# A change to a kernel

A Trainium2 kernel in raw Bass. Each change is traced through the code before it is run; then its result is given, and at the end why.

## The inputs

From the reference program:

~~~python
D_MODEL = 1024
BATCH = 1
SEQ = 512
DEPTH = 1
POOL_WINDOWS = (2, 4, 8, 16)
POOL_GROUPS = len(POOL_WINDOWS)
POOL_GROUP_DIM = D_MODEL // 16
POOL_WIDTH = POOL_GROUPS * POOL_GROUP_DIM
ATTN_PATTERNS = ((128, 1), (512, 4), (2048, 16))
N_ATTN_GROUPS = len(ATTN_PATTERNS)
HEAD_DIM = 64
HEADS_PER_GROUP = 4
N_ATTN_HEADS = N_ATTN_GROUPS * HEADS_PER_GROUP
ATTN_WIDTH = N_ATTN_HEADS * HEAD_DIM
ATTN_OUT_WIDTH = HEADS_PER_GROUP * HEAD_DIM
ROPE_THETA = 10000.0
BLOCK = 128
N_BRANCHES = 2
IN_WIDTH = POOL_WIDTH + 3 * ATTN_WIDTH + N_BRANCHES * D_MODEL
D_FF = ((8 * D_MODEL // 3 + 255) // 256) * 256
N_MOD = 9
EPS = 1e-6
DEPTH_2 = 2
N_MIXERS = 2
N_CONV_LAYERS = (DEPTH_2 + N_MIXERS - 1) // N_MIXERS
N_ATTN_LAYERS = DEPTH_2 // N_MIXERS
CONV_WIDTH = 3
N_HEADS = 16
KV_LATENT = 128
N_IDX_HEADS = 8
IDX_DIM = 64
TOPK_MAX = 256
Q_BLOCK = 128
ATTN_IN_WIDTH = N_HEADS * KV_LATENT + KV_LATENT + N_IDX_HEADS * IDX_DIM + IDX_DIM + N_IDX_HEADS
N_BUCKETS = 32
def setup_inputs(seed=0):
    out = dict(first_inputs(seed))
    for name, value in second_inputs(seed + 1).items():
        if name != "x":
            out[name + "_2"] = value
    return out
def setup_inputs(seed=0):
    import zlib
    import numpy as np
    out = dict(_drawn_inputs(seed))
    spreads = {}
    factors = {'g_norm_ffn1': 4.297,
     'g_norm_mix': 4.205,
     'pool_scale': 2.729,
     'g_norm_ffn2': 4.483,
     'kv_norm_g_2': 8.0,
     'kidx_ln_g_2': 8.0,
     'kidx_ln_b_2': 8.0,
     'router_bg_2': 6.78,
     'router_be_2': 8.0}
    for name, (base, spread) in spreads.items():
        noise = np.random.default_rng([zlib.crc32(name.encode()), seed]).standard_normal(out[name].shape)
        drawn = base * np.exp(spread * noise) if base else spread * noise
        out[name] = __import__('jax').numpy.asarray(drawn.astype(out[name].dtype))
    for name, factor in factors.items():
        out[name] = (out[name] * factor).astype(out[name].dtype)
    return out
~~~

## The kernel

This version passes the check below. Parts that the changes do not touch are left out, as marked.

~~~python
from contextlib import ExitStack
import numpy as np
import concourse.bass as bass
from concourse import mybir
F32 = mybir.dt.float32
I32 = mybir.dt.int32
U32 = mybir.dt.uint32
F32R = mybir.dt.float32r
ALU = mybir.AluOpType
ACT = mybir.ActivationFunctionType
AXX = mybir.AxisListType.X
P = 128
SEQ = 512
D = 1024
KT = D // P
# ... lines 16 to 88 left out
        for half in range(2):
# ... lines 90 to 102 left out
        self.eng, self.sem, self.n = eng, sem, 0
# ... lines 104 to 108 left out
def build(nc, A, out):
    with ExitStack() as ctx:
# ... lines 111 to 113 left out
        def sem(name):
            if name not in _sems:
                _sems[name] = ctx.enter_context(nc.semaphore(name))
            return _sems[name]
        H = sb("H", [P, KT, SEQ])
        HT = H[:].rearrange("p k s -> p (k s)").rearrange("p (t d) -> p t d", t=TT)
        with nc.sbuf_tensor("U", [P, KT, SEQ], F32) as U:
            pass
        SEL = sb("picked", [P, TT, PAIRS], F32R)
# ... lines 123 to 155 left out
        before = keep[:, CC["before"]:CC["before"] + P]
        counting = keep[:, CC["count"]:CC["count"] + 2 * MAX_TURNS]
        lane = keep[:, CC["lane"]:CC["lane"] + P]
        invf = keep[:, CC["invf"]:CC["invf"] + 1]
        fold = keep[:, CC["fold"]:CC["fold"] + 32]
        turn_sign = keep[:, CC["turn"]:CC["turn"] + 1]
        def area(at, *shape):
            n = int(np.prod(shape))
            assert at + n <= 28544, (at, shape)
            v = arena[:, at:at + n]
            if len(shape) == 2:
                v = v.rearrange("p (a b) -> p a b", a=shape[0])
            if len(shape) == 3:
                v = v.rearrange("p (a b c) -> p a b c", a=shape[0], b=shape[1])
            return v
        def rounded(at, a, b):
            assert at + a * b <= 28544
            return parts[:, at:at + a * b].rearrange("p (a b) -> p a b", a=a)
        def col(name, i=0):
            return par[:, PC[name] + i:PC[name] + i + 1]
        spread = nc.dram_tensor("bias_spread", [P, HEADS2, 640], F32, kind="Internal").ap()
        scratch = nc.dram_tensor("bias_rows", [HEADS2, 640], F32, kind="Internal").ap()
        lnrows = nc.dram_tensor("ln_rows", [8, D], F32, kind="Internal").ap()
        xtok = area(0, TT, D)
        G = area(0, FT, SEQ)
        AC = area(11264, 2, 2, 256)
        AROW = area(11264, 2, 512)
        CZ = area(8192, KT, 32)
        UP = (rounded(12288, KT, SEQ), rounded(16384, KT, SEQ))
        UP_MIX = (rounded(4096, KT, SEQ), rounded(9728, KT, SEQ))
        WHI = rounded(20480, WBUF, CHUNK)
        STAGE = [SEL[:, h:h + 2].rearrange("p t d -> p (t d)").rearrange("p (k s) -> p k s", k=4) for h in (0, 2)]
        UM = (ring_low[:, 4:6].rearrange("p r c -> p (r c)").rearrange("p (k s) -> p k s", k=KT),
              SEL[:].rearrange("p t d -> p (t d)").rearrange("p (k s) -> p k s", k=KT))
        UQ = (ring_low[:, 0:2].rearrange("p r c -> p (r c)").rearrange("p (k s) -> p k s", k=KT), UM[1])
        WHM = rounded(14432, 3, CHUNK)
        WHG = rounded(20576, 1, CHUNK)
        WHO = rounded(22624, 1, CHUNK)
        WHQ = rounded(2048, 3, CHUNK)
        Q = area(0, 6, SEQ)
        K = area(3072, 6, SEQ)
        MG = area(0, KT, SEQ)
        V = area(6144, 3, TT, 256)
        S1 = area(9216, 4, 768)
        PT1 = area(12288, 2, 768)
        PB = area(9216, 2, 528)
        PS2 = area(10272, 2, 528)
        PS4 = area(11328, 2, 528)
        PRC = area(12384, 2, SEQ)
        PD = area(13408, 2, SEQ)
        GT = area(14432, 16, SEQ)
        cosT = area(22624, SEQ)
        sinT = area(23136, SEQ)
        band = area(23648, CLASSES, SEQ)
        mod4 = area(25696, P)
        wpool = area(25952, 2, P)
        YA = area(26208, 2, SEQ)
        YP = area(27232, 2, SEQ)
        RT = area(26208, 2, SEQ)
        RT2 = area(9216, SEQ)
        TB = area(26624, 3, SEQ)
        posi = arena[:, 26624:26624 + SEQ].bitcast(I32)
# ... lines 218 to 221 left out
        BC = area(3080, KT, SEQ)
        XTH = rounded(0, TT, D)
        XTL = rounded(12288, KT, SEQ)
        OH = rounded(20480, TT, P)
        OH32 = OH.bitcast(F32)
        EQ = area(20992, 2, TT, P)
        BEFORE = rounded(21504, 1, P)[:, 0]
        ONES = rounded(21632, 1, P)[:, 0]
# ... lines 230 to 232 left out
        EAZ = rounded(23552 + 832, 7, 64)
        EA = EAZ[:, 3:7]
        NUMBER = rounded(21760, 1, EXPERTS)[:, 0]
        YH = rounded(23552, 2, 512)
        YL = rounded(24576, 2, 512)
        XG = area(25600, D)
        OHT = rounded(26624, 1, SEQ)[:, 0]
# ... lines 240 to 354 left out
        for j in range(4):
            for which, at in enumerate((1024, 2048, 0)):
                stream_a.append((tall(A["conv_w_in"], at + 256 * j, 256), KT, 256,
                                 ("conv_c", "conv_h", "conv_b")[which], 2 * j + 2))
        outs(stream_a, "conv_out", A["conv_w_out"], KT)
# ... lines 360 to 386 left out
        for which in "ab":
            for n, slot in enumerate(slots[which]):
# ... lines 389 to 398 left out
        for name, which, ns in [
# ... lines 400 to 407 left out
                ("conv_out", "a", range(first["conv_out"], first["conv_out"] + 4)),
# ... lines 409 to 413 left out
        tiles_at, n_ = {}, 0
        for name, m in (("ffn0", KT), ("ffn0_out", 2 * FT), ("mix", KT), ("mix_out", KT), ("ffn1", KT), ("ffn1_out", 2 * FT),
                        ("conv", KT), ("conv_out", KT), ("dsa_q", TT),
                        ("dsa_out", 2 * HEADS2)):
            tiles_at[name] = n_
# ... lines 419 to 462 left out
        def landed(eng, which, n, more=0):
            eng.wait_ge(sem(f"w_{slots[which][n]}"), 16 * count[which][n] + more)
        ATT = dict(mm=16, s=16, max=16, e=16, ri=16, p=16, tp=8, pt=8, pv=16, y=8)
        OUTS = ("ffn0_out", "mix_out", "ffn1_out", "conv_out", "dsa_out")
        block = ctx.enter_context(nc.Block())
        def first_turn(eng, layer):
            return eng.value_load(plan[0:1, 0:1], min_val=QUADS, max_val=MAX_TURNS) if layer else 0
        def last_turn(eng, layer):
            low = (layer + 1) * QUADS - 1
            return eng.value_load(plan[0:1, 1:2], min_val=low, max_val=(layer + 1) * MAX_TURNS - 1)
        @block.sync
        def _(sp):
            def load(which, n):
                src, nk, cols, _, _ = streams[which][n]
                slot = slots[which][n]
                if isinstance(src, list):
                    for piece, c0, c1 in src:
                        sp.dma_start(wview(slot, nk, cols)[:, :, c0:c1], piece).then_inc(sem(f"w_{slot}"), 16)
                    return
                sp.dma_start(wview(slot, nk, cols), src).then_inc(sem(f"w_{slot}"), 16)
            def rows_of(layer, j, e):
                w = ("exp_w1", "exp_w3", "exp_w2")[j]
                one = A[w][layer, e:e + 1] if isinstance(e, int) else A[w][layer, bass.ds(e, 1)]
                return one.rearrange("a (p k) n -> p (a k) n", p=P)
            def matrix(layer, j, i, e):
                dst = W13[i][:, j].rearrange("p (k n) -> p k n", k=KT) if j < 2 else W2[i]
                sp.dma_start(dst, rows_of(layer, j, e)).then_inc(sem(f"w_e{3 * i + j}"), 16)
            def row_half(layer, i, f, e, ready):
                sp.dma_start(W2[i][:, f], rows_of(layer, 2, e)[:, f]).then_inc(sem(ready), 16)
            def first_rows_whole():
                sp.nop().then_inc(sem("w_first"), 32)
            def ahead(layer, e):
                for j in range(2):
                    sp.dma_start(AHEAD[:, j].rearrange("p (k n) -> p k n", k=KT), rows_of(layer, j, e)).then_inc(sem("w_ahead"), 16)
            for n in range(len(stream_a)):
                if n == 2:
                    sp.dma_start(xtok, A["x"].rearrange("a (t p) d -> p (a t) d", p=P)).then_inc(sem("x_in"), 16)
                if freed["a"][n]:
                    s, v = freed["a"][n]
                    sp.wait_ge(sem(s), v)
                load("a", n)
            for layer in range(2):
                used = last_use["ab"[layer]]
                name = ("conv_out", "dsa_out")[layer]
                sp.wait_ge(*((sem("ffn1_out_used"), 12), (sem("att_max"), ATT["max"] + 64))[layer])
                for j in range(2):
                    matrix(layer, j, 0, 0)
                for slot in range(2, 6):
                    s, v = used[slot]
                    sp.wait_ge(sem(s), v)
                    matrix(layer, slot % 2, slot // 2, slot // 2)
                sp.wait_ge(sem("t_low"), tiles_at[name] + (2 * HEADS2 if layer else KT))
                for j in range(2):
                    matrix(layer, j, 3, 3)
                sp.wait_ge(sem(name + "_used"), 8 if layer else 4)
                for i in range(QUAD):
                    matrix(layer, 2, i, i)
                first_rows_whole()
                sp.wait_ge(sem("resid_tp"), 4 * layer + 4)
                ahead(layer, QUAD)
                sp.wait_ge(sem("moe_plan"), layer + 1)
                def quad(q, ended):
                    for i in range(1, QUAD):
                        for j in range(2):
                            sp.wait_ge(sem("turn_ab"), ended * 2 + (1 + i // 2))
                            matrix(layer, j, i, q * QUAD + i)
                    sp.wait_ge(sem("turn_y"), ended * 2 + 2)
                    whole = QUAD if not isinstance(q, int) else 2
                    for i in range(whole):
                        matrix(layer, 2, i, q * QUAD + i)
                    if whole == QUAD:
                        first_rows_whole()
                        return
                    for f, ready in enumerate(("w_first", None)):
                        for i in range(2, QUAD):
                            row_half(layer, i, f, q * QUAD + i, ready or f"w_e{3 * i + 2}")
                with sp.Fori(1, QUADS - 1) as q:
                    quad(q, sp.value_load(FREED[0:1, bass.ds(q, 1)], min_val=0, max_val=2 * MAX_TURNS - 2))
                    for j in range(2):
                        sp.wait_ge(sem(f"w_e{j}"), q * 16 + 16 * (1 + QUADS * layer))
                    ahead(layer, q * QUAD + QUAD)
                quad(QUADS - 1, sp.value_load(FREED[0:1, QUADS - 1:QUADS], min_val=0, max_val=2 * MAX_TURNS - 2))
                if layer == 0:
                    last = last_turn(sp, 0)
                    for n in range(len(stream_b)):
                        if n < 4:
                            sp.wait_ge(sem("turn_ab"), last * 2 + 2)
                        else:
                            s, v = freed["b"][n]
                            sp.wait_ge(sem(s), v)
                        load("b", n)
            pieces = [(t, slice(0, D)) for t in range(3)] + [(3, slice(0, 512)), (3, slice(512, D))]
            for i, (t, C) in enumerate(pieces):
                sp.wait_ge(sem("final"), i + 1)
                sp.dma_start(out[0, P * t:P * t + P, C], HT[:, t, C]).then_inc(sem("stored"), 16)
            sp.wait_ge(sem("stored"), 80)
        @block.gpsimd
        def _(pool):
# ... lines 561 to 577 left out
            pool.wait_ge(sem("side_out"), 1)
# ... lines 579 to 617 left out
            for layer in range(2):
                pool.wait_ge(sem("moe_plan"), layer + 1)
                with pool.Fori(1, QUADS) as q:
                    ended = pool.value_load(FREED[0:1, bass.ds(q, 1)], min_val=0, max_val=2 * MAX_TURNS - 2)
                    pool.wait_ge(sem("w_ahead"), q * 32 + 32 * (QUADS - 1) * layer)
# ... lines 623 to 625 left out
                if layer:
# ... lines 627 to 630 left out
                else:
# ... lines 632 to 645 left out
                    for i in range(HEADS2, 4 * HEADS2):
                        qb, h = i // HEADS2, i % HEADS2
                        n = (qb + 1) * P
                        if i >= HEADS2 + 3:
                            pool.wait_ge(sem("att_max"), ATT["max"] + i - 2)
# ... lines 651 to 662 left out
        def _(act):
# ... lines 664 to 667 left out
            def evac(dst, src, s):
                A_(dst, src, ACT.Copy).then_inc(sem(s), 1)
# ... lines 670 to 686 left out
            def tile_high(dst, src):
                A_(dst, src, ACT.Copy).then_inc(sem("t_high"), 1)
            def out_high(name, kts, rhs, dst, ready, norm_no=None, staged=False):
                n = 2 * -(-kts // 4)
                for q in range(n):
                    if name == "mix_out" and q == 1:
                        pass
                    elif q or name == "mix_out":
                        weights_high(split_at[name] + q)
                    if (kts > KT or q < n // 2) and (q or not staged):
                        if kts > KT and q >= 2:
                            act.wait_ge(sem(name + "_used"), q - 1)
                        k0 = 4 * (q % (n // 2))
                        for k in range(k0, min(k0 + 4, kts)):
                            if q < n // 2:
                                ready(k)
                            tile_high(dst[0][:, out_slot(name, q) + k - k0], rhs(k))
                    if name == "mix_out" and q == 1:
                        weights_high(split_at[name] + q)
                    if q == n // 2 + 1 and norm_no is not None:
                        squares(norm_no, range(4))
# ... lines 708 to 711 left out
            def norm(i, shift, split=False):
# ... lines 713 to 730 left out
                for k in range(KT):
# ... lines 732 to 734 left out
                    if split:
                        A_(UP[0][:, k], U[:, k], ACT.Identity, bias=shift(k)).then_inc(sem("t_high"), 1)
                        continue
                    A_(U[:, k], U[:, k], ACT.Identity, bias=shift(k)).then_inc(sem("u"), 1)
                    if k:
                        act.wait_ge(sem("u"), k)
                        tile_high(UM[0][:, k - 1], U[:, k - 1])
                if i == 1:
                    act.wait_ge(sem("u"), KT)
                    tile_high(UM[0][:, KT - 1], U[:, KT - 1])
            def ffn(i):
# ... lines 746 to 763 left out
                act.wait_ge(sem("t_low"), tiles_at[f"ffn{i}"] + KT)
                for k in range(4):
                    act.wait_ge(sem("ffn_g"), base + k + 1)
                    tile_high(STAGE[0][:, k], G[:, k])
# ... lines 768 to 772 left out
                out_high(f"ffn{i}_out", FT, lambda k: G[:, k], UP, ready, 1 + 2 * i, True)
# ... lines 774 to 791 left out
                A_(UQ[0][:, :, P * t:P * t + P], U[:, :, P * t:P * t + P], ACT.Copy).then_inc(sem("t_high"), 1)
# ... lines 793 to 913 left out
            evac(LROW[0:64], bank[7][0:64, 64:64 + P], "side_out")
# ... lines 915 to 921 left out
            def halves_swapped(r, src):
                if r >= 2:
                    act.wait_ge(sem("rope"), r - 1)
                for at in range(0, P, 32):
                    A_(bank[4 + r % 2][at:at + 32, :], src[at ^ 32:(at ^ 32) + 32, :], ACT.Copy)
            for m in range(MIX):
                act.wait_ge(sem("mix_tile"), m + 1)
                src = bank[m % 4][:]
                if 6 <= m < 18:
                    halves_swapped(m - 6, bank[m % 4])
                if m < 4:
                    evac(V[:, 0, m], src[:, 0:256], "mix_evac")
                elif m < 6:
                    evac(PB[:, m - 4, 16:528], src, "mix_evac")
                elif m < 12:
                    act.wait_ge(sem("tables"), 2)
                    evac(Q[:, m - 6], src, "mix_evac")
                elif m < 18:
                    evac(K[:, m - 12], src, "mix_evac")
                else:
                    evac(V[:, 1:3, m - 18], src.rearrange("p (g n) -> p g n", g=2), "mix_evac")
# ... lines 943 to 951 left out
            def exponential(p):
                for s in range(2):
                    u = 2 * p + s
                    act.wait_ge(sem("att_max"), u + 1)
# ... lines 956 to 963 left out
                act.wait_ge(sem("att_tp"), p + 1)
                act.wait_ge(sem("att_pv"), 2 * p)
                for s in range(2):
                    st.did(A_(PT1[:, s, 0:512], bank[4 + s][:], ACT.Copy))
                A_(PT1[:, :, 512:768], bank[6][:].rearrange("p (s n) -> p s n", s=2), ACT.Copy).then_inc(sem("att_pt"), 1)
            exponential(0)
            branch_gate(0)
            scaled(0)
            for p in range(1, 8):
                exponential(p)
                branch_gate(2 * p - 1)
                scaled(p)
                turned(p - 1)
                if p < 7:
                    weights_high(split_at["gates"] + p + 1)
                branch_gate(2 * p)
            turned(7)
            branch_gate(15)
            out_high("mix_out", KT, lambda k: MG[:, k], UP_MIX, lambda k: act.wait_ge(sem("merged"), k + 1), 2)
            weights_high(split_at["ffn1"])
            weights_high(split_at["ffn1"] + 1)
            norm(2, lambda k: mod[:, 48 + k:49 + k], True)
            ffn(1)
            for i in range(2):
                weights_high(split_at["conv"] + i)
            norm(3, lambda k: epsc[:, 2:3], True)
# ... lines 990 to 996 stand in the diff
                evac(HT[:, g // 2, 512 * (g % 2):512 * (g % 2) + 512], bank[6 + g % 2][:], "side_out")
            for d in range(KT):
                act.wait_ge(sem("conv_c"), d + 1)
                if d >= 2:
                    act.wait_ge(sem("conv_u"), d - 1)
# ... lines 1002 to 1012 stand in the diff
            weights_high(split_at["dsa_qi"])
            weights_high(split_at["dsa_qi"] + 1)
            weights_high(split_at["dsa_q"])
            act.wait_ge(sem("var"), 1)
            A_(DS[:, 216:224], DS[:, 192:200], ACT.Sqrt).then_inc(sem("sdev"), 1)
            for t in range(4):
                act.wait_ge(sem("qi_mm"), t + 1)
                evac(QI[:, t], bank[t][:], "qi")
                if t == 1:
                    weights_high(split_at["dsa_q"] + 1)
            def query(h):
                act.wait_ge(sem("dsa_q"), h + 1)
                A_(Q2[:, h], query_bank(h)[:], ACT.Copy, scale=-LATENT ** -0.5).then_inc(sem("q2"), 1)
            query(0)
            query(1)
            act.wait_ge(sem("kv_tp"), 1)
            evac(CKVT, bank[6][:], "kvt")
            act.wait_ge(sem("kv_tp"), 2)
            evac(KIT, bank[7][:], "kvt")
            m = 0
            for qb in range(1, TT):
                for h in range(IDX_HEADS):
                    act.wait_ge(sem("idx_mm"), m + 1)
                    if m >= 2:
                        act.wait_ge(sem("idx_acc"), m - 1)
                    A_(IR[:, m % 2, 0:(qb + 1) * P], bank[m % 4][:, 0:(qb + 1) * P], ACT.Relu,
# ... lines 1039 to 1045 left out
            for i in range(len(units) + 3):
                if i < len(units):
                    n = (units[i][0] + 1) * P
                    act.wait_ge(sem("att_max"), ATT["max"] + i + 1)
                    A_(S2[:, i % 4, 0:n], S2[:, i % 4, 0:n], ACT.Exp, scale=-1.0, bias=DS[:, i:i + 1],
                       accum_out=DS[:, 64 + i:65 + i]).then_inc(sem("att_e"), 1)
                if 0 <= i - 1 < len(units):
                    u = i - 1
                    n = (units[u][0] + 1) * P
                    act.wait_ge(sem("att_ri"), ATT["ri"] + u + 1)
                    A_(S2[:, u % 4, 0:n], S2[:, u % 4, 0:n], ACT.Copy, scale=DS[:, 128 + u:129 + u])\
                        .then_inc(sem("att_p"), 1)
                if i >= 3:
                    u = i - 3
                    n = (units[u][0] + 1) * P
                    if u % 2 == 0:
                        act.wait_ge(sem("att_tp"), ATT["tp"] + u + 1)
                        if u >= 8:
                            act.wait_ge(sem("att_pv"), ATT["pv"] + u // 4 - 1)
# ... lines 1065 to 1068 left out
            act.wait_ge(sem("att_tp"), ATT["tp"] + 64)
            out_high("dsa_out", HEADS2, lambda k: Q2[:, k], UP,
                     lambda k: act.wait_ge(sem("att_y"), ATT["y"] + 13 + k // 4))
# ... lines 1072 to 1074 left out
        def _(dve):
# ... lines 1076 to 1124 left out
            def tile_low(m, pair, at, src):
                dve.wait_ge(sem("t_high"), m + 1)
                TTn(pair[1][:, at], src, pair[0][:, at].bitcast(F32), ALU.subtract).then_inc(sem("t_low"), 1)
            def out_low(name, kts, rhs, pair, first_half, presum=None, idle={}, half_at=None, staged=False):
                n = 2 * -(-kts // 4)
                m = tiles_at[name]
                for q in range(n):
                    if q in idle:
                        idle[q]()
                    if q == (half_at or n // 2 + 1):
                        first_half()
                    if q:
                        weights_low(split_at[name] + q)
                    if name != "mix_out" and (kts > KT or q < n // 2):
                        k0 = 4 * (q % (n // 2))
                        for k in range(k0, min(k0 + 4, kts)):
                            if q or not (staged or name == "dsa_out"):
                                tile_low(m, pair, out_slot(name, q) + k - k0, rhs(k))
                            m += 1
                    if presum is not None and q == min(n // 2 + 2, n - 1):
                        dve.wait_ge(sem("squares"), 8 * presum - 4)
                        st.did(TTn(U[:, 0], U[:, 0], U[:, 1], ALU.add))
                        st.did(TTn(U[:, 2], U[:, 2], U[:, 3], ALU.add))
                        st.wait()
                        TTn(U[:, 0], U[:, 0], U[:, 2], ALU.add).then_inc(sem("presum"), 1)
# ... lines 1150 to 1154 left out
            def norm(i, gain, parts_of=None, shift=None):
                roots(i)
                dve.wait_ge(sem("rstd"), i + 1)
                def rest(k):
                    dve.wait_ge(sem("t_high"), tiles_at[parts_of] + k + 1)
                    high_part = UP[0][:, k].bitcast(F32)
                    if shift is None:
                        i = TTn(UP[1][:, k], U[:, k], high_part, ALU.subtract)
                    else:
                        i = STT(out=UP[1][:, k], in0=U[:, k], scalar=shift(k), in1=high_part,
# ... lines 1165 to 1173 left out
            def ffn(i):
# ... lines 1175 to 1189 left out
                def pair(c, it, s_next):
                    n = 3 if c in (0, 10) else 2
                    for s in range(2):
# ... lines 1193 to 1198 left out
                        if c == 10 and s == 0:
                            for k in range(4):
                                tile_low(tiles_at[f"ffn{i}_out"] + k, STAGE, k, G[:, k])
# ... lines 1202 to 1224 left out
                out_low(f"ffn{i}_out", FT, lambda k: G[:, k], UP,
                        lambda: gated_add(f"ffn{i}_out", 6, 16 * i, 0), 1 + 2 * i,
                        {4: modulation} if i else {2: angles, 4: modulation}, staged=True)
# ... lines 1228 to 1238 left out
            def deep_add(j, t, half, src):
                n = 4 * j + (4 + t if half else t) + 1
                h = HT[:, t, 512 * half:512 * half + 512]
                STT(out=h, in0=h, scalar=ALPHA, in1=src, op0=ALU.mult, op1=ALU.add).then_inc(sem("ht"), 1)
# ... lines 1243 to 1356 left out
            for k in range(KT):
                dve.wait_ge(sem("t_high"), tiles_at["ffn0"] + k + 1)
                STT(out=UP[1][:, k], in0=U[:, k], scalar=mod[:, k:k + 1], in1=UP[0][:, k].bitcast(F32),
# ... lines 1360 to 1365 left out
            for k in range(KT):
# ... lines 1367 to 1370 left out
                tile_low(tiles_at["mix"] + k, UM, k, U[:, k])
# ... lines 1372 to 1389 left out
            def masked(p):
# ... lines 1391 to 1404 left out
                for s in range(2):
# ... lines 1406 to 1408 left out
                    nc.vector.tensor_reduce(small[:, u:u + 1], S1[:, u % 4], AXX, ALU.max, negate=True)\
                        .then_inc(sem("att_max"), 1)
# ... lines 1411 to 1431 left out
            for d in range(KT):
# ... lines 1433 to 1437 left out
                st.wait()
                TTn(MG[:, d], MG[:, d], RT2[:], ALU.add).then_inc(sem("merged"), 1)
                if d == 1:
                    weights_low(split_at["mix_out"])
                if d:
                    tile_low(tiles_at["mix_out"] + d - 1, UP_MIX, d - 1, MG[:, d - 1])
            tile_low(tiles_at["mix_out"] + KT - 1, UP_MIX, KT - 1, MG[:, KT - 1])
            out_low("mix_out", KT, lambda k: MG[:, k], UP_MIX, lambda: gated_add("mix_out", 2, 8, 0), 2)
            weights_low(split_at["ffn1"])
            gated_add("mix_out", 2, 8, 1)
            weights_low(split_at["ffn1"] + 1)
            norm(2, lambda k: gains[:, 16 + k:17 + k], "ffn1", lambda k: mod[:, 48 + k:49 + k])
            ffn(1)
            weights_low(split_at["conv"])
            gated_add("ffn1_out", 6, 16, 1)
            weights_low(split_at["conv"] + 1)
            norm(3, lambda k: col("g_final", k), "conv")
            weights_low(split_at["conv"] + 2)
            st.did(nc.vector.memset(CU[:, :, 0:2], 0.0))
            st.wait()
            for d in range(KT):
                b3 = 3 * (d % 2)
                cu, cv = CU[:, d % 2], CV[:, d % 2]
                dve.wait_ge(sem("conv_cg"), d + 1)
                dve.wait_ge(sem("conv_h"), d + 1)
                TTn(cu[:, 2:SEQ + 2], bank[b3 + 1][:], CG[:, d % 2], ALU.mult).then_inc(sem("conv_u"), 1)
                dve.wait_ge(sem("conv_u"), d + 1)
# ... lines 1465 to 1470 stand in the diff
                dve.wait_ge(sem("conv_b"), d + 1)
                TTn(BC[:, d], bank[b3 + 2][:], cv, ALU.mult).then_inc(sem("conv_bc"), 1)
                if d % 2 and d < 7:
                    weights_low(split_at["conv"] + 3 * (d // 2 + 1) + 2)
            def deep_out(name, n, j, half, tiles=range(TT)):
# ... lines 1476 to 1482 stand in the diff
            def moe(l):
                dve.wait_ge(sem("rows"), 16 * 12)
                T4 = range(TT)
                r = RK
                best, first_of, best1, best2 = r[:, 0:4], r[:, 4:8], r[:, 8:12], r[:, 12:16]
                oh12, back = r[:, 20:52].rearrange("p (t e) -> p t e", t=TT), r[:, 52:60]
                negm, gden, dif, ex = r[:, 64:68], r[:, 68:72], r[:, 72:76], r[:, 76:80]
                w0, w1, d0, d1 = WT[:, 0:4], WT[:, 4:8], PICK[:, 0:4], PICK[:, 4:8]
                cnt, top4, turns, cum, ones16 = r[:, 144:208], r[:, 208:224], r[:, 224:240], r[:, 240:256], r[:, 256:272]
                whole = r[:, 272:288].bitcast(I32)
                at_quad, before_it = r[:, 528:528 + MAX_TURNS], r[:, 624:624 + MAX_TURNS]
                el, oh, tie, oh1, oh2, rest8 = [r[:, at:at + 32].rearrange("p (t e) -> p t e", t=TT)
                                                for at in (336, 368, 400, 432, 464, 496)]
                E0, E1, tmp = [r[:, at:at + 256].rearrange("p (t n) -> p t n", t=TT) for at in (528, 1792, 1536)]
                past = r[:, 1280:1280 + MAX_TURNS * QUADS].rearrange("p (i q) -> p i q", i=MAX_TURNS)
                pairs = lambda v: v.rearrange("p t (g e) -> p t g e", g=GROUPS)
                over_e = lambda v: v.unsqueeze(3).broadcast_to([P, TT, GROUPS, PER_GROUP])
                over_g = lambda v: v.unsqueeze(2).broadcast_to([P, TT, GROUPS, PER_GROUP])
                over_8 = lambda v: v.unsqueeze(2).broadcast_to([P, TT, 8])
                back4 = back.unsqueeze(1).broadcast_to([P, TT, 8])
                def leading(values, top, hot):
                    seq(TTn(tie, values, over_8(top), ALU.is_equal))
                    seq(TTn(tie, tie, back4, ALU.mult))
                    seq(nc.vector.tensor_reduce(first_of, tie, AXX, ALU.max))
                    seq(TTn(hot, back4, over_8(first_of), ALU.is_equal))
                st.did(TSc(back, counting[:, 0:8], -1.0, 8.0, ALU.mult, ALU.add))
# ... lines 1509 to 1658 left out
            def row_rests(t):
                dve.wait_ge(sem("kv_mm"), t + 1)
                dve.wait_ge(sem("t_high"), tiles_at["dsa_q"] + t + 1)
# ... lines 1662 to 1747 left out
            for i in range(len(units) + 8):
                if i < len(units):
# ... lines 1750 to 1752 left out
                    dve.wait_ge(sem("att_mm"), ATT["mm"] + i + 1)
                    if i >= 4:
                        dve.wait_ge(sem("att_tp"), ATT["tp"] + i - 3)
# ... lines 1756 to 1759 left out
                    nc.vector.tensor_tensor_reduce(S, bank[i % 2][:, 0:n], added, 1.0, 3.0e38,
                                                   ALU.add, ALU.min, DS[:, i:i + 1]).then_inc(sem("att_max"), 1)
                if 0 <= i - 1 < len(units):
                    u = i - 1
                    dve.wait_ge(sem("att_e"), ATT["e"] + u + 1)
                    nc.vector.reciprocal(DS[:, 128 + u:129 + u], DS[:, 64 + u:65 + u]).then_inc(sem("att_ri"), 1)
                if i >= 3 and i % 2 == 0 and i - 3 < len(units):
                    u = i - 3
                    n = (units[u][0] + 1) * P
                    dve.wait_ge(sem("att_tp"), ATT["tp"] + u + 1)
                    if u >= 8:
                        dve.wait_ge(sem("att_pv"), ATT["pv"] + u // 4 - 1)
                    nc.vector.tensor_copy(probs(u), bank[3][:, 0:n].rearrange("p (j q) -> p j q", q=P))\
                        .then_inc(sem("turned_odd"), 1)
                for g in given_at(i - 1):
                    qb, h = units[4 * g]
                    dve.wait_ge(sem("att_pv"), ATT["pv"] + g + 1)
                    nc.vector.tensor_copy(Q2[:, h:h + 4, qb * P:qb * P + P],
                                          bank[4 + g % 2][:].rearrange("p (h q) -> p h q", h=4)).then_inc(sem("att_y"), 1)
                    if g == 14:
                        for k in range(4):
                            tile_low(tiles_at["dsa_out"] + k, UP, out_slot("dsa_out", 0) + k, Q2[:, k])
# ... lines 1782 to 1784 left out
            out_low("dsa_out", HEADS2, lambda k: Q2[:, k], UP, lambda: deep_out("dsa_out", 4, 2, 0), half_at=6)
# ... lines 1786 to 1788 left out
        def _(pe):
# ... lines 1790 to 1851 left out
            def passes(o, w, cols, x, first_, last_):
                for n, (a, b) in enumerate(((w[0], x[0]), (w[0], x[1]), (w[1], x[0]))):
# ... lines 1854 to 1856 left out
            def ffn(i):
                a, b, g, base, s0 = sem("ffn_a"), sem("ffn_b"), sem("ffn_g"), FT * i, split_at[f"ffn{i}"]
                def pair(c, r, it):
                    for s in range(2):
# ... lines 1861 to 1864 left out
                        if it is None and r == s == 0:
                            tiles = [(which, k) for which in range(2) for k in range(KT)]
                            for which, k in sorted(tiles, key=lambda v: v[1]) if i else tiles:
                                if i == 0 and k == 0:
                                    pe.wait_ge(sem("w_low"), s0 + which + 1)
                                pe.wait_ge(sem("t_low"), tiles_at[f"ffn{i}"] + k + 1)
                                x = passes(bank[which][:], both(s0 + which), (k, slice(0, P)),
                                           (UP[0][:, k], UP[1][:, k]), k == 0, k == KT - 1)
                                if k == KT - 1:
                                    x.then_inc((a, b)[which], 1)
                        for which, sm in enumerate((a, b)) if it is not None or r + s else ():
# ... lines 1876 to 1878 left out
                            for k in range(KT):
                                x = passes(bank[2 * s + which][:], w, (k, slice(P * s, P * s + P)),
                                           (UP[0][:, k], UP[1][:, k]), k == 0, k == KT - 1)
# ... lines 1882 to 1887 left out
                outproj(f"ffn{i}_out", FT, UP, 1 + 2 * i)
            def outproj(name, kts, x, norm_no=None):
                i, t = split_at[name], tiles_at[name]
                n = -(-kts // 4)
                def product(half, c, k, d):
                    q = half * n + c
                    at = 4 * (q % 2) + k - 4 * c
                    src = STAGE if out_first(name) and q == 0 else x
                    return passes(bank[(4 * half + d) ^ out_first(name)][:], both(i + q),
                                  (k - 4 * c, slice(P * d, P * d + P)), (src[0][:, at], src[1][:, at]), k == 0, k == kts - 1)
# ... lines 1898 to 1902 left out
                            pe.wait_ge(sem("ffn_g"), FT * (1 + (name == "ffn1_out")))
                            ada_fold(a0, a1)
                        if a1 and half == 1 and c == 0:
                            pe.wait_ge(sem("ada_mod"), a1)
                        pe.wait_ge(sem("w_low"), i + half * n + c + 1)
                        if half == 0 or c < n - 1:
                            for k in tiles:
                                pe.wait_ge(sem("t_low"), t + k + (half * kts if kts > KT else 0) + 1)
                                for d in range(4):
                                    last = product(half, c, k, d)
                            last.then_inc(sem(name + "_used"), 1)
                            continue
                        if norm_no is not None:
                            sums(norm_no, 0, True, "presum", 1 + OUTS.index(name))
                        pe.wait_ge(sem("t_low"), t + kts + (kts if kts > KT else 0))
                        for d in range(4):
                            for k in tiles:
                                last = product(half, c, k, d)
                            if d < 3:
                                last.then_inc(sem("out_bank"), 1)
                            else:
                                last.then_inc(sem(name + "_used"), 1)
                            if d == 2 and norm_no is not None:
                                sums(norm_no, 4, False, "squares", 8 * norm_no - 3)
            def token_output(name, kts, x, turn, logits):
                i, tl, n = split_at[name], tiles_at[name], kts // 4
                def product(half, c, k, t):
# ... lines 1930 to 1940 stand in the diff
                    ready(half, c)
                    for k in range(4 * c, 4 * c + 4):
                        for t in range(TT):
                            last = product(half, c, k, t)
                    last.then_inc(sem(name + "_used"), 1)
                for t in range(TT):
                    for c in (n - 2, n - 1):
                        if t == 0:
                            ready(1, c)
                        for k in range(4 * c, 4 * c + 4):
                            last = product(1, c, k, t)
                        if t == TT - 1:
                            last.then_inc(sem(name + "_used"), 1)
                            if c == n - 2:
                                turn(2)
                    if t < TT - 1:
                        last.then_inc(sem("out_bank"), 1)
                        if t:
                            turn(t - 1)
                        if t == 2:
                            logits(0)
                logits(1)
                logits(2)
                turn(3)
                logits(3)
            def turn_tokens(j, t):
                for h in range(2):
# ... lines 1968 to 1974 left out
            def logits_of(l, t):
                for k in range(4):
                    for half, ready in enumerate(("u_low", "u_high")):
# ... lines 1978 to 1993 left out
            for m in range(4, MIX):
                pe.wait_ge(sem("mix_evac"), m - 3)
                if m < 18:
                    c, j = (m - 4) // 2, m % 2
                    pe.wait_ge(sem("w_low"), split_at["mix"] + c + 1)
                    for k in range(KT):
                        if m == 4:
                            pe.wait_ge(sem("t_low"), tiles_at["mix"] + k + 1)
                        x = passes(bank[m % 4][:], both(split_at["mix"] + c), (k, slice(P * j, P * j + P)),
                                   (UM[0][:, k], UM[1][:, k]), k == 0, k == KT - 1)
                else:
# ... lines 2005 to 2007 left out
                    for k in range(KT):
                        w = [v[:, at:at + 2, 256 * k:256 * k + 256] for v, at in ((WHM, 1), (ring_low, lo))]
                        for n, (a, b) in enumerate(((UM[0], w[0]), (UM[0], w[1]), (UM[1], w[0]))):
# ... lines 2011 to 2073 left out
            for d in range(KT):
# ... lines 2075 to 2078 left out
                for b, y in enumerate((YP, YA)):
# ... lines 2080 to 2087 left out
            def residual(g):
                pe.wait_ge(sem("normed"), 32)
                if g >= 2:
                    pe.wait_ge(sem("side_out"), g)
                for k in range(4):
                    x = tp(bank[6 + g % 2][:, P * k:P * k + P], U[:, 4 * (g % 2) + k, P * (g // 2):P * (g // 2) + P], ident)
                x.then_inc(sem("side_tp"), 1)
            for j in range(4):
                for s in range(2):
                    d = 2 * j + s
                    if d >= 2:
                        pe.wait_ge(sem("conv_bc"), d - 1)
                    names = ("conv_c", "conv_h", "conv_b")
                    if d == 0:
                        pe.wait_ge(sem("w_low"), split_at["conv"] + 2)
                        for k in range(KT):
                            pe.wait_ge(sem("t_low"), tiles_at["conv"] + k + 1)
                            for which in range(2):
                                x = passes(bank[which][:], both(split_at["conv"] + which), (k, slice(0, P)),
                                           (UP[0][:, k], UP[1][:, k]), k == 0, k == KT - 1)
                                if k == KT - 1:
                                    x.then_inc(sem(names[which]), 1)
                    for which in range(3) if d else (2,):
                        n = split_at["conv"] + 3 * j + which
                        pe.wait_ge(sem("w_low"), n + 1)
                        w = both(n)
                        for k in range(KT):
                            x = passes(bank[3 * s + which][:], w, (k, slice(P * s, P * s + P)),
# ... lines 2116 to 2123 stand in the diff
                def residual_back(t):
                    for h in range(2):
                        for k in range(4):
                            x = tp(bank[RESID_BANKS[t][h]][:, P * k:P * k + P], U[:, 4 * h + k, P * t:P * t + P], ident)
                    x.then_inc(sem("resid_tp"), 1)
                residual_back(0)
                residual_back(1)
                pe.wait_ge(sem("moe_ge"), 8 * l + 3)
                counts = bank[5][:, 0:320].rearrange("p (t n) -> p t n", n=EXPERTS)
                mm(counts, ONES, NUMBER.unsqueeze(1).broadcast_to([P, 5, EXPERTS]), start=True, stop=False)
                pe.wait_ge(sem("moe_ea"), l + 1)
                mm(counts[:, 0:4], BEFORE, EA, start=False, stop=False)
                for j in range(TT):
                    x = mm(counts[:, 1:5], ONES, EAZ[:, 3 - j:7 - j], start=False, stop=(j == 3))
                x.then_inc(sem("moe_rank"), 1)
                residual_back(2)
                pe.wait_ge(sem("resid"), 8 * l + 1)
                residual_back(3)
                def gather(i, first_=False):
                    if not first_:
                        pe.wait_ge(sem("turn_oh"), i * 4 + 4)
                    if l or not isinstance(i, int) or i:
                        pe.wait_ge(sem("turn_back"), i)
                    for h in range(2):
                        for t in range(TT):
                            if first_ and h == 0:
                                pe.wait_ge(sem("turn_oh"), i * 4 + (t + 1))
# ... lines 2151 to 2213 left out
                def scatter(i, t, h, at):
                    for j, part in enumerate((YH, YL)):
# ... lines 2216 to 2252 left out
                def last_scatter(t, h):
                    for j, part in enumerate((YH, YL)):
# ... lines 2255 to 2298 left out
            for t in range(TT):
                pe.wait_ge(sem("t_high"), tiles_at["dsa_q"] + t + 1)
# ... lines 2301 to 2310 left out
            for t in range(TT):
                pe.wait_ge(sem("t_low"), tiles_at["dsa_q"] + t + 1)
# ... lines 2313 to 2362 left out
            def logits(u):
                qb, h = units[u]
                n = (qb + 1) * P
                if u >= 2:
                    pe.wait_ge(sem("att_max"), ATT["max"] + u - 1)
# ... lines 2368 to 2371 left out
            def turned(u):
                if u % 2:
                    pe.wait_ge(sem("turned_odd"), u // 2 + 1)
                else:
                    pe.wait_ge(sem("att_pt"), ATT["pt"] + u // 2 + 1)
            for i in range(len(units) + 7):
                if i < len(units):
                    logits(i)
                if 0 <= i - 3 < len(units):
                    u = i - 3
                    pe.wait_ge(sem("att_p"), ATT["p"] + u + 1)
# ... lines 2383 to 2388 left out
                if i >= 7 and g < 16 and j <= units[4 * g][0]:
                    qb = units[4 * g][0]
                    if j == 0:
                        turned(4 * g + 2)
                        turned(4 * g + 3)
                        if g >= 2:
                            pe.wait_ge(sem("att_y"), ATT["y"] + g - 1)
# ... lines 2396 to 2398 left out
            pe.wait_ge(sem("att_y"), ATT["y"] + 16)
            token_output("dsa_out", HEADS2, UP, lambda t: turn_tokens(2, t), lambda t: logits_of(1, t))
# ... lines 2401 to 2431 left out
~~~

## The check

Each version is built for the chip and then run in the instruction-level simulator with its race detector on. The run must end, and the outputs must be finite and agree with the reference within bounds. A version can fail by a data race, a semaphore race, a deadlock, NaN or inf, wrong values, a read of memory that it has not written, or a refusal by the build. The simulator fills memory that was never written with NaN and refuses most reads of bytes that still belong to an earlier tile. The race detector takes semaphore waits and drains, with what follows from them, as order. Queue order serves between TensorE's matmuls and transposes, except in the row-tile case below; on another engine it does not order a compute instruction's write after an earlier compute instruction's read, whatever the distance. It also counts as data races, when nothing orders them, two engines on one PSUM bank and 32-partition quadrant, reads included; two matmuls from different row tiles of one tiling mode into one bank and quadrant; and two Pool instructions in which different Q7 cores both read or both write the same 16 partitions, the cores being counted from each operand's start partition. A wait on an engine's compute instruction covers its earlier compute instructions. Most reads of SBUF or PSUM bytes last written under another tensor's name are refused, padding included.

## Change 1, to the kernel above

~~~diff
--- before.py
+++ after.py
@@ -990,7 +990,7 @@
             weights_high(split_at["conv"] + 2)
             def conv_ready(k):
                 act.wait_ge(sem("conv_bc"), k + 1)
-                if k == 0:
+                if k == 4:
                     act.wait_ge(sem("conv_b"), 8)
             def residual(g):
                 act.wait_ge(sem("side_tp"), g + 2)
@@ -1002,11 +1002,14 @@
                 evac(CG[:, d % 2], bank[3 * (d % 2)][:], "conv_cg")
                 if d:
                     residual(d - 1)
+                if 2 <= d < 6:
+                    act.wait_ge(sem("conv_bc"), d - 1)
+                    tile_high(STAGE[0][:, d - 2], BC[:, d - 2])
                 if d % 2:
                     for i in range(3 if d < 7 else 1):
                         weights_high(split_at["conv"] + 3 * (d // 2 + 1) + i)
             residual(7)
-            out_high("conv_out", KT, lambda k: BC[:, k], UP, lambda k: conv_ready(k))
+            out_high("conv_out", KT, lambda k: BC[:, k], UP, lambda k: conv_ready(k), staged=True)
             layer_norm(0)
             moe(0)
             layer_norm(1)
@@ -1465,6 +1468,8 @@
                 seq(TSc(cv, cu[:, 0:SEQ], col("conv_k", d), None, ALU.mult))
                 seq(STT(out=cv, in0=cu[:, 1:SEQ + 1], scalar=col("conv_k", 8 + d), in1=cv, op0=ALU.mult, op1=ALU.add))
                 seq(STT(out=cv, in0=cu[:, 2:SEQ + 2], scalar=col("conv_k", 16 + d), in1=cv, op0=ALU.mult, op1=ALU.add))
+                if 2 <= d < 6:
+                    tile_low(tiles_at["conv_out"] + d - 2, STAGE, d - 2, BC[:, d - 2])
                 if d % 2:
                     for i in range(2 if d < 7 else 1):
                         weights_low(split_at["conv"] + 3 * (d // 2 + 1) + i)
@@ -1476,7 +1481,7 @@
                 for t in tiles:
                     bank_ready(name, n, half, t)
                     deep_add(j, t, half, bank[4 * half + t][:])
-            out_low("conv_out", KT, lambda k: BC[:, k], UP, lambda: None)
+            out_low("conv_out", KT, lambda k: BC[:, k], UP, lambda: None, staged=True)
             dve.wait_ge(sem("side_out"), 9)
             deep_out("conv_out", 2, 0, 0)
             layer_norm(0, lambda t: deep_out("conv_out", 2, 0, 1, (t,)))
@@ -1930,11 +1935,15 @@
                     q = half * n + c
                     at = out_slot(name, q) + k - 4 * c
                     w = both(i + q)
-                    for m, (a, b) in enumerate(((x[0], w[0]), (x[0], w[1]), (x[1], w[0]))):
+                    src = STAGE if name == "conv_out" and c == 0 else x
+                    for m, (a, b) in enumerate(((src[0], w[0]), (src[0], w[1]), (src[1], w[0]))):
                         last = mm(bank[4 * half + t][:], a[:, at, P * t:P * t + P], b[:, k - 4 * c, :],
                                   start=(k == m == 0), stop=(k == kts - 1 and m == 2))
                     return last
                 def ready(half, c):
+                    if name == "conv_out" and (half, c) == (1, 0):
+                        pe.wait_ge(sem("conv_bc"), 8)
+                        pe.wait_ge(sem("side_out"), 9)
                     pe.wait_ge(sem("w_low"), i + half * n + c + 1)
                     pe.wait_ge(sem("t_low"), tl + 4 * c + 4 + (kts if half and kts > KT else 0))
                 for half, c in [(0, c) for c in range(n)] + [(1, c) for c in range(n - 2)]:
@@ -2116,8 +2125,8 @@
                                        (UP[0][:, k], UP[1][:, k]), k == 0, k == KT - 1)
                         x.then_inc(sem(names[which]), 1)
                     residual(d)
-            pe.wait_ge(sem("conv_bc"), 8)
-            pe.wait_ge(sem("side_out"), 9)
+            pe.wait_ge(sem("conv_bc"), 7)
+            pe.wait_ge(sem("conv_cg"), 8)
             pe.wait_ge(sem("rows"), 16 * 12)
             token_output("conv_out", KT, UP, lambda t: turn_tokens(0, t), lambda t: logits_of(0, t))
             def moe(l):
~~~

### Trace

1. The hunks, in order.
 - ACT `conv_ready`: the `conv_b` ≥ 8 wait moves from k = 0 to k = 4.
 - ACT conv loop: for d = 2..5, a wait on `conv_bc` and a `tile_high` from BC[d-2] to STAGE[0][d-2] (tensor SEL), incrementing `t_high`. `out_high("conv_out")` gets `staged=True`.
 - DVE conv loop: for d = 2..5, a `tile_low` into STAGE[1][d-2], incrementing `t_low`.
 - DVE `out_low("conv_out")` gets `staged=True`.
 - PE `token_output`: chunk 0 of conv_out reads STAGE. Waits on `conv_bc` 8 and `side_out` 9 move into `ready(1, 0)`.
 - PE before `token_output`: `conv_bc` 7 and `conv_cg` 8 instead of `conv_bc` 8 and `side_out` 9.

2. Tile counts. `tiles_at` gives conv 8 tiles, then conv_out; call the conv_out base T. `norm(3, ..., True)` makes the 8 conv increments of `t_high`, bringing it to T. ACT at d = 2, 3, 4, 5 brings it to T+1, T+2, T+3, T+4. `tile_low(tiles_at["conv_out"] + d - 2, ...)` waits `t_high` ≥ T + d - 1, that is T+1 at d = 2 and T+4 at d = 5. These match. `norm`'s `rest` makes the conv `t_low` increments before the DVE loop, so `t_low` goes T+1..T+4 as well.

3. The staged tail. With n = 4, `out_high` at q = 0 fails `(q or not staged)`. At q = 1 it has k0 = 4 and writes tiles 4..7, reaching T+8. `out_low` at q = 0 skips `tile_low` but still runs `m += 1` four times, so q = 1 starts at m = T+4 and waits T+5. No tile is missing or doubled. The waits `tl + 4` and `tl + 8` on PE, and SP's `tiles_at[name] + KT`, keep their meaning.

4. Does ACT read BC[d-2] after it is written? DVE's `TTn(BC[:, d], ...)` increments `conv_bc`, giving d+1 after trip d. ACT waits d-1: at d = 2 the value 1 covers BC[0], and at d = 5 the value 4 covers BC[3]. DVE's own read of BC[d-2] in `tile_low` is a same-engine read after write. The Trainium skill's VectorE page says the DRAIN after every DVE op does not make that safe. Here the `t_high` wait follows an ACT instruction that came after the `conv_bc` wait, so the write is ordered through ACT. It also orders the read of STAGE[0].

5. Can ACT and DVE wait on each other?
 - ACT d = 2: `conv_bc` 1 needs DVE trip 0, which needs CG 0 and `conv_b` 1. The weights for that are prepared before both loops (`conv + 2`).
 - ACT d = 3: `conv_bc` 2 needs DVE trip 1. Its `weights_low` of conv+3 and +4 follow ACT's `weights_high` at the end of ACT d = 1, already issued.
 - ACT d = 4: `conv_bc` 3 needs DVE trip 2, whose new wait is T+1, made in ACT d = 2.
 - ACT d = 5: `conv_bc` 4 needs DVE trip 3, whose new wait T+2 is met in ACT d = 3. Its weights conv+6 and +7 are also from ACT d = 3.
 - DVE trip 5 waits T+4 from ACT d = 5, which needs only `conv_bc` 4.
 Each edge points to earlier work.

6. PE within that cycle. ACT d first runs `residual(d - 1)`, waiting `side_tp` ≥ d+1. PE issues `residual(d - 1)` before any product of trip d, and it waits `side_out` d-1, which ACT's `residual(d - 3)` supplies (after `residual(g)` the count is g+2, LROW having given 1). PE trip d itself waits `conv_bc` d-1, a DVE trip already free of ACT d. At d = 5, PE waits `conv_bc` 4, and DVE trip 3 needs ACT d = 3 only. No cycle closes.

7. Who used STAGE before? ffn1_out's products read it at `q == 0` on PE. The first new ACT write is at d = 2, after `conv_c` ≥ 3, a later PE instruction, so the reads are covered. DVE's write to STAGE[1] follows its `conv_h` wait likewise. Both writes use views of SEL, the same tensor PE reads, so no name changes. SEL is F32R, as UP is, so the operand is legal.

8. Is the staged data read by the right index? `at = out_slot(name, q) + k - 4 * c`. Tile k of chunk 0 sits at STAGE index k, so `out_slot` must give 0 for q = 0 and q = 2. Its body is left out. The ffn path pairs `out_slot` on ACT and DVE with `4 * (q % 2)` on PE, which gives 0 for both. Whether conv_out takes another branch cannot be seen. `c == 0` covers both halves, so half 1 never reads the unwritten UP tiles 0..3 of this output; chunk 1 reads UP 4..7.

9. UP overwritten too early? PE's conv_b products read UP[0] and UP[1] until `conv_b` 8. The first overwrite is now UP[0][4], and `conv_ready(4)` waits `conv_b` 8 just before it. DVE's UP[1][4] waits T+5 behind that. `weights_high(split_at["conv_out"] + 1)` on ACT now runs before that wait; formerly it ran after. With WHI at 20480 and chunks of 2048 words (WBUF at most 3), it reuses a slot of j = 3 weights, and its own freeing wait is in left-out lines. The table at 398 onwards has per-weight entries including conv_out, so the earlier wait need not have served it; this stays unseen.

10. PSUM for half 0. Products write `bank[4 * half + t]`, banks 0..3. Trip 6 used banks 0, 1, 2: ACT's read of bank 0 is covered by `conv_cg` 8, DVE's read of bank 1 (`conv_u` 7) and bank 2 by `conv_bc` 7. Trip 7 used 3, 4, 5: bank 3 is read by ACT only, and `conv_cg` 8 is that read. Remaining activity during half 0 is DVE on banks 4 and 5, and ACT `residual` on banks 6 and 7. None shares a bank with 0..3. The PSUM page's bank × quadrant warning is therefore met.

11. PSUM for half 1. Banks 4 and 5 need `conv_bc` 8, banks 6 and 7 need `side_out` 9 (`residual(7)` gives 7+2). For n = 2 the list `range(n - 2)` is empty, so the first half-1 product comes after `ready(1, 0)` at t = 0, c = 0, which now holds both waits. Later t values follow on the PE queue.

12. Who overwrites SEL after conv_out? The last STAGE read is `product(1, 0, k, 3)`, after `logits(0)` but before `logits(3)`. SEL's name is "picked", and gathers are issued by PE after the whole `token_output`, so an evacuation of them is ordered later. Scratch writes of `layer_norm` or of the routing lie in left-out lines; none printed names SEL. SP's W2 loads wait `conv_out_used` 4, which includes the t = 3 reads. Its loads into W13 go to ring slots 2..5 and the arena rather than SEL.

13. The added `tile_low` sits between `seq(...)` on cv and the `conv_b` wait. It touches neither cv nor cu, and increments `t_low` rather than the counter behind `st`. Each semaphore waited on in the new lines has a single incrementing engine, so no foreign increment can meet them.

14. Weighing. No fault follows from the printed lines. The riskiest new access is PE's early write of bank 3 in half 0, closed by `pe.wait_ge(sem("conv_cg"), 8)`. Next is UP[0][4], closed by `if k == 4`. What remains is unseen: `out_slot`, the wait inside `weights_high`, and any scratch use of SEL. The forecast is a pass.

Verdict before the run: it passes the check (chance of passing: 85 in 100).

### Result

The version failed with a data race.

~~~text
RaceCondition: Single-core race (core 0)
READ(U) without proper synchronization with prior op WRITE(picked) which is Activation instruction #477, but this READ is only synchronized with Activation instructions through #474.
Prior Instruction I-1940 : ACT Activation wait:S[conv_bc]>=1 out=[dt.float32r@picked_set:[[4096, 128], [1, 512]]] in=[dt.float32@arena_set+3080:[[28544, 128], [1, 512]], 0, 1, 0] func=ActivationFunctionType.Copy  update:S[t_high]++1
Current Instruction I-10878 :  PE Matmult wait:S[side_out]>=2 out=[dt.float32@bank6_set:[[512, 128], [1, 128]]] in=[dt.float32@keep_set:[[642, 128], [1, 128]], dt.float32@U_set+128:[[4096, 128], [1, 128]]] start_tensor_calc=True stop_tensor_calc=True is_transpose=True tile_size=(128, 128) tile_position=(0, 0) 
~~~

## Trying a fix

The allocation of `U` ends at its `pass`, and `SEL` ("picked"), also 4096 words wide, takes its bytes: `STAGE[0]` is `U[:, 0:4]`, `STAGE[1]` is `U[:, 4:8]`. ACT #477, waiting `conv_bc` 1, is the new `tile_high` at d = 2, overwriting `U[:, 0]`. PE's I-10878 reads `U_set+128`: `residual(2)`, k = 0, whose `side_out` 2 covers ACT only through #474. Reads of `U` go on to `residual(7)`, so all eight staging writes come too early. One repair is to finish those transposes before staging. Delaying staging alone would put it behind `conv_b` 8 and undo the overlap. The residuals need only `normed` 32 and banks 6 and 7, so two per trip free `U` after trip 3; staging fits trips 4 to 7.

~~~diff
--- before.py
+++ after.py
@@ -1001,13 +1001,13 @@
                     act.wait_ge(sem("conv_u"), d - 1)
                 evac(CG[:, d % 2], bank[3 * (d % 2)][:], "conv_cg")
-                if d:
-                    residual(d - 1)
-                if 2 <= d < 6:
-                    act.wait_ge(sem("conv_bc"), d - 1)
-                    tile_high(STAGE[0][:, d - 2], BC[:, d - 2])
+                if 1 <= d <= 4:
+                    residual(2 * d - 2)
+                    residual(2 * d - 1)
+                if d >= 4:
+                    act.wait_ge(sem("conv_bc"), d - 3)
+                    tile_high(STAGE[0][:, d - 4], BC[:, d - 4])
                 if d % 2:
                     for i in range(3 if d < 7 else 1):
                         weights_high(split_at["conv"] + 3 * (d // 2 + 1) + i)
-            residual(7)
             out_high("conv_out", KT, lambda k: BC[:, k], UP, lambda k: conv_ready(k), staged=True)
             layer_norm(0)
@@ -1469,6 +1469,6 @@
                 seq(STT(out=cv, in0=cu[:, 1:SEQ + 1], scalar=col("conv_k", 8 + d), in1=cv, op0=ALU.mult, op1=ALU.add))
                 seq(STT(out=cv, in0=cu[:, 2:SEQ + 2], scalar=col("conv_k", 16 + d), in1=cv, op0=ALU.mult, op1=ALU.add))
-                if 2 <= d < 6:
-                    tile_low(tiles_at["conv_out"] + d - 2, STAGE, d - 2, BC[:, d - 2])
+                if d >= 4:
+                    tile_low(tiles_at["conv_out"] + d - 4, STAGE, d - 4, BC[:, d - 4])
                 if d % 2:
                     for i in range(2 if d < 7 else 1):
@@ -2125,5 +2125,7 @@
                                        (UP[0][:, k], UP[1][:, k]), k == 0, k == KT - 1)
                         x.then_inc(sem(names[which]), 1)
-                    residual(d)
+                    if d < 4:
+                        residual(2 * d)
+                        residual(2 * d + 1)
             pe.wait_ge(sem("conv_bc"), 7)
             pe.wait_ge(sem("conv_cg"), 8)
~~~

ACT passes `side_tp` 9 in trip 4 before its first staging write; DVE follows through `t_high`, so every `U` read precedes both. Counts stay 9 for `side_out` and T+4 for staging. PE's `residual(2d + 1)` needs an evacuation from ACT trip d, which of that trip needs only `conv_c`, its other waits being on earlier work, so no cycle closes. The main risk is unseen: `layer_norm` scratch or a turn's evacuation in `U` during half 1. A column-wise evacuation would follow its own products, which favours a pass. Chance of passing: 73 in 100.

The patched version passed the check.

The pass confirms that finishing the residuals before staging removes the race: the patch cures it, though it was not run on a chip. Staging starts two trips later, at d = 4. The hunks were not tested singly. "whose `side_out` 2 covers ACT only through #474" is wrong: `side_out` 2 is the evacuation of `residual(0)`, before that trip's `weights_high` calls; #474 is the reach of all PE's waits. The column-wise evacuation in the forecast guessed at left-out lines.

## Why change 1 failed

The rule comes from the message and the Trainium skill's architecture page: unsynchronised engines on the same memory are a real hazard. Before the change, `conv_out` was split only into UP, so nothing printed wrote SEL during the conv loop. Making PE wait for the staging write before it reads `U` would not do: `residual(4)` follows ACT's d = 3, so it reads BC data on every schedule. A chip would be harmed too (not run).

The trace in hindsight. Step 7 went wrong. It said "Both writes use views of SEL, the same tensor PE reads, so no name changes" and asked only who had used STAGE, never whose bytes lie under `picked`. Three adjacent printed lines, `with nc.sbuf_tensor("U", ...) as U:`, `pass` and `SEL = sb("picked", ...)`, were the cue. `UM[1]` maps SEL as KT × SEQ, the size of U.

Step 6 followed `residual` through its semaphores without setting its operand `U[:, 4 * (g % 2) + k, ...]` beside the new writes. Even g from 2 on read what STAGE[0] covers, and odd g from 3 on what STAGE[1] covers.

Step 12 looked only for later overwriters of SEL, not for what SEL overwrites. Step 14 said "No fault follows from the printed lines", which is false: the allocation of U and SEL and the operand of `residual` are printed. It ranked PSUM bank 3 as the riskiest access and so missed the one that failed. Steps 2, 3, 5, 10 and 11 hold on recount.

To carry over. When a change writes an existing staging buffer in a new phase, find every tensor whose bytes it shares, here the one released just before it was allocated, and check that each read which still needs the old data is ordered before the new write, not only the reads by the buffer's own readers.
